# A change to a kernel

A Trainium2 kernel in Tile. Each change is traced through the code before it is run; then its result is given, and at the end why.

## The inputs

From the reference program:

~~~python
D_MODEL = 1024
BATCH = 1
SEQ = 512
DEPTH = 2
CTX_LEN = 256
GRID_W = 64
N_MIXERS = 4
D_FF = 4 * D_MODEL
NORM_EPS = 1e-6
ROPE_THETA = 10000.0
CONV_W = 4
CONV_PAD = (2, 1)
CHUNK = 64
GDN_QK_HEADS = 8
GDN_V_HEADS = 16
GDN_HEAD_DIM = 128
GDN_KEY_DIM = GDN_QK_HEADS * GDN_HEAD_DIM
GDN_VALUE_DIM = GDN_V_HEADS * GDN_HEAD_DIM
GDN_CONV_DIM = 2 * GDN_KEY_DIM + GDN_VALUE_DIM
GDN_IN_DIM = GDN_CONV_DIM + GDN_VALUE_DIM + 4 * GDN_V_HEADS
RET_HEADS = 4
RET_DK = 256
RET_DV = 512
RET_KEY_DIM = RET_HEADS * RET_DK
RET_VALUE_DIM = RET_HEADS * RET_DV
RET_IN_DIM = 2 * RET_KEY_DIM + 2 * RET_VALUE_DIM
LRU_WIDTH = 1280
LRU_BLOCKS = 10
LRU_BLOCK_W = LRU_WIDTH // LRU_BLOCKS
LRU_C = 8.0
SWA_Q_HEADS = 16
SWA_KV_HEADS = 4
SWA_GROUP = SWA_Q_HEADS // SWA_KV_HEADS
SWA_HEAD_DIM = 64
SWA_WINDOW = 128
SWA_BLOCK = 128
SWA_Q_DIM = SWA_Q_HEADS * SWA_HEAD_DIM
SWA_KV_DIM = SWA_KV_HEADS * SWA_HEAD_DIM
SWA_IN_DIM = SWA_Q_DIM + 2 * SWA_KV_DIM
~~~

The reference program's inputs, by name, type and shape:

~~~text
x: float32 [1, 512, 1024]
c: float32 [1, 1024]
ctx: float32 [1, 256, 1024]
c_ctx: float32 [1024]
norm_mix_g: float32 [2, 1024]
norm_ffn_g: float32 [2, 1024]
w_mod: float32 [2, 1024, 6144]
b_mod: float32 [2, 6144]
w_ff1: float32 [2, 1024, 4096]
w_ff2: float32 [2, 4096, 1024]
norm_out_g: float32 [1024]
gdn_w_in: float32 [1, 1024, 6208]
gdn_conv_w: float32 [1, 4, 4096]
gdn_a_log: float32 [1, 2, 16]
gdn_dt_bias: float32 [1, 2, 16]
gdn_norm_g: float32 [1, 128]
gdn_w_out: float32 [1, 2048, 1024]
ret_w_in: float32 [1, 1024, 6144]
ret_decay_logit: float32 [1, 2, 4]
ret_norm_g: float32 [1, 2048]
ret_w_out: float32 [1, 2048, 1024]
lru_w_in: float32 [0, 1024, 2560]
lru_conv_w: float32 [0, 4, 1280]
lru_conv_b: float32 [0, 1280]
lru_w_gate: float32 [0, 2, 10, 128, 256]
lru_b_gate: float32 [0, 2, 10, 256]
lru_lambda: float32 [0, 2, 1280]
lru_w_out: float32 [0, 1280, 1024]
swa_w_in: float32 [0, 1024, 1536]
swa_sink: float32 [0, 16]
swa_w_out: float32 [0, 1024, 1024]
~~~

## The kernel

This version passes the check below. Parts that the changes do not touch are left out, as marked.

~~~python
import math
import itertools
from contextlib import ExitStack
import concourse.bass as bass
import concourse.tile as tile
from concourse import mybir
from concourse.masks import make_identity
from concourse._compat import with_exitstack
F32 = mybir.dt.float32
F32R = mybir.dt.float32r
AF = mybir.ActivationFunctionType
ALU = mybir.AluOpType
PSUM = bass.MemoryType.PSUM
DRAM = bass.MemoryType.DRAM
D = 1024
NC_T = 256
NL_T = 512
T = NC_T + NL_T
NT = T // 128
DFF = 4096
EPS = 1e-6
NCH = 6
CH = 128
NEG = -1.0e30
YD = 1
PRI = 300
PS = 250
P2 = 400
ZN = (6,)
GATE = 6
SC0 = (3, 4)
RG = 2
WP = 200
ORDER0 = ((0,), (1,), (2, 3), (4, 5))
GROUPS = [(0, 1), (3, 4), (2, 5)]
class Trunk:
    def __init__(self, ctx, tc, ins, out, dbg):
        self.ctx, self.tc, self.nc = ctx, tc, tc.nc
        self.i, self.out, self.dbg = ins, out, dbg or {}
    def pool(self, es, name, bufs=1, **kw):
        if kw.get("space") is not DRAM:
            kw.setdefault("reuse_waits", "tile")
        return es.enter_context(self.tc.tile_pool(name=name, bufs=bufs, **kw))
    def split(self, hi, lo, src, scale=None):
        nc = self.nc
        if scale is None:
            nc.scalar.activation(out=hi, in_=src, func=AF.Copy)
            nc.vector.tensor_tensor(out=lo, in0=src, in1=hi.bitcast(F32), op=ALU.subtract)
        else:
            nc.scalar.activation(out=hi, in_=src, func=AF.Copy, scale=scale)
            nc.vector.scalar_tensor_tensor(
                out=lo, in0=src, scalar=scale, in1=hi.bitcast(F32), op0=ALU.mult, op1=ALU.subtract
            )
    def w_cols(self, src, parts=2):
        n = 8 // parts
        res = []
        for h in range(parts):
            raw = self.wraw.tile([128, n, 128], F32, tag="raw", name="raw")
            if callable(src):
                src(raw, h * n, n)
            else:
                self.nc.sync.dma_start(
                    out=raw, in_=src[h * n * 128:(h + 1) * n * 128].rearrange("(k p) f -> p k f", p=128))
            hl = self.whl.tile([128, 2, n, 128], F32R, tag="hl", name="hl")
            self.split(hl[:, 0], hl[:, 1], raw)
            res.append(hl)
        return lambda a, k: res[k // n][:, a, k % n, :]
    def w_block(self, w, row, col):
        raw = self.wraw.tile([128, 2, 512], F32, tag="raw", name="raw")
        self.nc.sync.dma_start(
            out=raw, in_=w[row:row + 256, col:col + 512].rearrange("(k p) f -> p k f", p=128))
        hl = self.whl.tile([128, 2, 2, 512], F32R, tag="hl", name="hl")
        self.split(hl[:, 0], hl[:, 1], raw)
        return hl
    def gemm_t(self, ps, w, xt, t0, n):
        nc = self.nc
        for k in range(8):
            for i, (a, b) in enumerate(((0, 0), (0, 1), (1, 0))):
                nc.tensor.matmul(
                    ps, lhsT=w(a, k), rhs=xt[:, b, k, t0:t0 + n],
                    start=(k == 0 and i == 0), stop=(k == 7 and i == 2))
    def setup(self):
# ... lines 83 to 85 left out
        self.ident = self.const.tile([128, 128], F32, name="ident")
        make_identity(nc, self.ident)
        self.ones = self.const.tile([128, 2], F32, name="ones")
        nc.vector.memset(self.ones, 1.0)
        self.mhalf = self.const.tile([128, 1], F32, name="mhalf")
        nc.vector.memset(self.mhalf, -0.5)
        self.onr = self.const.tile([128, 128], F32R, name="onr")
        nc.vector.tensor_copy(self.onr, self.ones[:, 0:1].to_broadcast([128, 128]))
        self.cst = self.const.tile([128, 16], F32, name="cst")
        self.modd = self.dram.tile([2, 2, 6 * D], F32, name="modd")
        self.xd = [self.dram.tile([T, D], F32, name=f"xd{n}") for n in range(2)]
        self.strips = self.dram.tile([4, 128, 896 + 640], F32, name="strips")
        self.xt = self.const.tile([128, 2, 8, T], F32R, name="xt")
    def rsq(self, out, in_):
        self.nc.gpsimd.tensor_tensor(
            out=out, in0=in_, in1=self.mhalf[:in_.shape[0]].to_broadcast(list(in_.shape)), op=ALU.pow
        )
    def mod_start(self, mp, pps, tag):
        nc = self.nc
        crow = mp.tile([16, 128], F32, name="crow")
        nc.sync.dma_start(out=crow[0:8], in_=self.i["c"].rearrange("o (k p) -> (o k) p", p=128))
        nc.sync.dma_start(out=crow[8:16], in_=self.i["c_ctx"].rearrange("(k p) -> k p", p=128))
        cs = mp.tile([40, 128], F32, name="cs")
# ... lines 109 to 111 left out
        ps = pps.tile([128, 40], F32, tag=tag, name="cps")
        nc.tensor.transpose(ps, cs, self.ident[:40, :40])
        nc.vector.tensor_copy(self.cst, ps[:, 0:16])
        col = mp.tile([128, 3, 8], F32, name="col")
# ... lines 116 to 118 left out
    def mod_cols(self, mp, pps, tags, col, xr):
        nc = self.nc
        vec = mp.tile([128, 2, 8, 2], F32, name="vec")
        for q in range(4):
            for ch in (1, 0):
                raw = mp.tile([128, 8, 256], F32, tag="mraw", name="mraw", bufs=4)
# ... lines 125 to 127 left out
                pr = pps.tile([2, 256], F32, tag=tags[ch], name="mps")
                for k in range(8):
                    nc.tensor.matmul(pr, lhsT=self.cst[:, k:16:8], rhs=raw[:, k], start=(k == 0), stop=(k == 7))
                row = mp.tile([2, 256], F32, tag="mrow", name="mrow", bufs=2)
                nc.scalar.activation(out=row, in_=pr, func=AF.Copy)
                ps = pps.tile([128, 2, 2], F32, tag="pp", name="mtps")
# ... lines 134 to 161 left out
    def mod_part(self, mp, pps, ptag, l, ch, n, n_v, nk, eng=None, rb=1):
# ... lines 163 to 165 left out
        accs = [mp.tile([128, 256], F32, tag=f"ma{v}", name=f"ma{v}") for v in range(n_v)]
        for f in range(8 // nk):
            raw = mp.tile([128, nk, 256], F32, tag="mraw", name="mraw", bufs=rb)
# ... lines 169 to 183 left out
        for v in range(n_v):
            hl = mp.tile([128, 2, 256], F32R, tag=f"mhl{v}", name="mhl")
# ... lines 186 to 189 left out
        for v in range(n_v):
            hl = hls[v]
            ps = pps.tile([128, 256], F32, tag=ptag, name="mps2")
# ... lines 193 to 195 left out
            m = mp.tile([128, 256], F32, tag=f"ma{v}", name="mb")[0:1]
# ... lines 197 to 199 left out
    def mod_rows(self, mp, pps, ptag, l, ch, n):
        nc = self.nc
        col = ch * D + n * 128
        m = mp.tile([2, 128], F32, tag="mrow", name="mrow")
        nc.sync.dma_start(out=m, in_=self.i["b_mod"][l:l + 1, col:col + 128].partition_broadcast(2))
        raw = mp.tile([128, 8, 128], F32, tag="mraw", name="mraw")
        nc.sync.dma_start(out=raw, in_=self.i["w_mod"][l, :, col:col + 128].rearrange("(k p) f -> p k f", p=128))
        yield
        ps = pps.tile([128, 128], F32, tag=ptag, name="mps2")
# ... lines 209 to 217 left out
    def bcast(self, pool, tag, ap, bufs=None):
        t = pool.tile([128, D], F32, tag=tag, name=tag, **({"bufs": bufs} if bufs else {}))
        self.nc.sync.dma_start(out=t, in_=ap.partition_broadcast(128))
        return t
    def norm_vecs(self, pool, l, g, sh, sc, n_v):
        nc = self.nc
        gb = self.bcast(pool, "gb", g)
        res = []
        for v in range(n_v):
            a = self.bcast(pool, f"nsc{v}", self.modd[l, v, sc * D:(sc + 1) * D])
            nc.vector.scalar_tensor_tensor(out=a, in0=a, scalar=1.0, in1=gb, op0=ALU.add, op1=ALU.mult)
            b = pool.tile([128, 8], F32, tag=f"nsh{v}", name="nsh")
            nc.sync.dma_start(out=b, in_=self.modd[l, v, sh * D:(sh + 1) * D].rearrange("(k p) -> p k", p=128))
            res.append((a, b))
        return res
    def norm_stat(self, pool, x):
        nc = self.nc
        junk = pool.tile([128, D], F32, tag="njunk", name="njunk")
        ms = pool.tile([128, 1], F32, tag="nms", name="nms", bufs=4)
        nc.scalar.activation(out=junk, in_=x, func=AF.Square, accum_out=ms)
        r = pool.tile([128, 1], F32, tag="nr", name="nr", bufs=4)
        nc.vector.tensor_scalar(out=r, in0=ms, scalar1=1.0 / D, scalar2=EPS, op0=ALU.mult, op1=ALU.add)
        self.rsq(r, r)
        return r, junk
    def norm_t(self, pool, pps, ptag, x, vec, t0, r=None):
# ... lines 243 to 245 left out
        else:
            xn = pool.tile([128, D], F32, tag="njunk", name="njunk")
        nc.vector.scalar_tensor_tensor(out=xn, in0=x, scalar=r, in1=vec[0], op0=ALU.mult, op1=ALU.mult)
        for half in range(2):
            ps = pps.tile([128, 4, 128], F32, tag=ptag, name="nps")
# ... lines 251 to 258 left out
    def src_x(self, t):
        if t < 2:
            return self.i["ctx"][0, t * 128:(t + 1) * 128, :]
        return self.i["x"][0, (t - 2) * 128:(t - 1) * 128, :]
    def layer0_mix(self):
# ... lines 264 to 268 left out
        psk = self.pool(es_a, "psk", space=PSUM)
        self.wraw = self.pool(es_a, "wraw0", bufs=2)
        self.whl = self.pool(es_a, "whl0", bufs=3)
        keep = self.pool(es_a, "keep")
        with ExitStack() as es:
# ... lines 274 to 277 left out
            raw = mpool.tile([128, 8, T], F32, name="xraw")
            def x_tile(t):
                x = npool.tile([128, D], F32, tag="x0", name="x0", bufs=3)
# ... lines 281 to 283 left out
                for half in range(2):
                    ps = psk.tile([128, 4, 128], F32, tag=("uo0", "uo1")[half], name="nps")
# ... lines 286 to 301 left out
        scan = self.pool(es_a, "scan")
        prep = self.pool(es_b, "prep")
        self.yd = self.dram.tile([16, 128, T], F32, name="yd")
        self.zd = self.dram.tile([16, 128, T], F32, name="zd")
        zs = iter(range(16))
        def fill_z():
            h = next(zs, None)
            if h is not None:
                self.z_tile(h, prep)
        st = [{} for _ in range(8)]
# ... lines 312 to 394 left out
    def gemm_pair(self, w):
        pl = self.psg.tile([128, 512], F32, tag="gl", name="gl", bufs=2)
        self.gemm_t(pl, w, self.xt, NC_T, NL_T)
        pc = self.psg.tile([128, 256], F32, tag=self.gc[0], name="gc", bufs=self.gc[1])
        self.gemm_t(pc, w, self.xt, 0, NC_T)
        return ((pl, NC_T, NL_T), (pc, 0, NC_T))
    def z_tile(self, h, prep):
        nc = self.nc
        w = self.w_cols(self.i["gdn_w_in"][0][:, 4096 + h * 128:4096 + (h + 1) * 128])
        zs = prep.tile([128, T], F32, tag="acc", name="zs", bufs=2)
        for ps, t0, n in self.gemm_pair(w):
            nc.scalar.activation(out=zs[:, t0:t0 + n], in_=ps, func=AF.Silu)
        nc.sync.dma_start(out=self.zd[h], in_=zs)
    def gdn_globals(self, keep, psk):
        nc = self.nc
        self.cw = keep.tile([128, 128], F32, name="cw")
        self.ng = keep.tile([128, 1], F32, name="ng")
        nc.sync.dma_start(out=self.ng, in_=self.i["gdn_norm_g"].rearrange("o p -> p o"))
        self.gs = keep.tile([128, 4, 16, NCH], F32, name="gs")
        self.eg = keep.tile([128, 2, 16, NCH], F32, name="eg")
        self.egl = keep.tile([128, 2, 16, NCH], F32, name="egl")
        self.gt = keep.tile([128, 2, 16, NCH], F32, name="gt")
        self.mask = keep.tile([128, 2, CH], F32, name="mask")
        self.gd = self.dram.tile([2, 16, T], F32, name="gd")
        gld = self.dram.tile([2, 16, NCH], F32, name="gld")
        with ExitStack() as es:
            gp = self.pool(es, "gp")
            cwr = gp.tile([128, 128], F32, name="cwr")
            nc.sync.dma_start(out=cwr, in_=self.i["gdn_conv_w"][0].rearrange("w (t p) -> (w t) p", p=128))
            ps = psk.tile([128, 128], F32, tag="pp", name="cwps")
            nc.tensor.transpose(ps, cwr, self.ident)
            nc.vector.tensor_copy(self.cw, ps)
            nc.vector.memset(self.mask, 0.0)
            m = self.mask
            nc.gpsimd.affine_select(
                out=m[:, 0, :], in_=m[:, 0, :], pattern=[[1, CH]], compare_op=ALU.is_ge, fill=NEG,
                base=0, channel_multiplier=-1,
            )
            nc.gpsimd.affine_select(
                out=m[:, 1, :], in_=m[:, 1, :], pattern=[[-1, CH]], compare_op=ALU.is_ge, fill=NEG,
                base=0, channel_multiplier=1,
            )
            def load_ab(raw, k0, n):
                nc.vector.memset(raw, 0.0)
                for d in range(2):
                    for ab in range(2):
                        c0 = 6144 + d * 32 + ab * 16
                        o0 = ab * 64 + d * 32
                        nc.sync.dma_start(
                            out=raw[:, :, o0:o0 + 16],
                            in_=self.i["gdn_w_in"][0, k0 * 128:(k0 + n) * 128, c0:c0 + 16].rearrange(
                                "(k p) f -> p k f", p=128))
            segs = self.gemm_pair(self.w_cols(load_ab))
            dtb = gp.tile([64, 1], F32, name="dtb")
            na = gp.tile([64, 1], F32, name="na")
            nc.vector.memset(dtb, 0.0)
            nc.vector.memset(na, 0.0)
            for d in range(2):
                nc.sync.dma_start(
                    out=dtb[d * 32:d * 32 + 16], in_=self.i["gdn_dt_bias"][0, d:d + 1].rearrange("o p -> p o"))
                nc.sync.dma_start(
                    out=na[d * 32:d * 32 + 16], in_=self.i["gdn_a_log"][0, d:d + 1].rearrange("o p -> p o"))
            nc.scalar.activation(out=na, in_=na, func=AF.Exp)
            nc.vector.tensor_scalar_mul(na, na, -1.0)
            gb = gp.tile([128, T], F32, name="gb")
            xa = gp.tile([64, T], F32, name="xa")
            for ps, t0, n in segs:
                nc.scalar.activation(out=gb[64:128, t0:t0 + n], in_=ps[64:128], func=AF.Sigmoid)
                nc.vector.tensor_scalar(
                    out=xa[:, t0:t0 + n], in0=ps[0:64], scalar1=dtb, scalar2=None, op0=ALU.add)
            e = gp.tile([64, T], F32, name="e")
            nc.scalar.activation(out=e, in_=xa, func=AF.Abs)
            nc.scalar.activation(out=e, in_=e, func=AF.Exp, scale=-1.0)
            nc.vector.tensor_scalar_add(e, e, 1.0)
            nc.scalar.activation(out=e, in_=e, func=AF.Ln)
            nc.vector.scalar_tensor_tensor(out=xa, in0=xa, scalar=0.0, in1=e, op0=ALU.max, op1=ALU.add)
            nc.vector.tensor_scalar(out=xa, in0=xa, scalar1=na, scalar2=None, op0=ALU.mult)
            cm = gp.tile([64, T], F32, name="cm")
# ... lines 473 to 482 left out
            gl = gp.tile([64, NCH], F32, name="gl")
# ... lines 484 to 487 left out
            glb = gp.tile([128, 2, 16, NCH], F32, name="glb")
            nc.sync.dma_start(out=glb, in_=gld.partition_broadcast(128))
            nc.scalar.activation(out=self.gt, in_=glb, func=AF.Exp)
            for tg in range(2):
                ps = psk.tile([128, 3, 128], F32, tag="pp", name="gtps")
                for t in range(3):
                    nc.tensor.transpose(
                        ps[:, t, :], gb[:, (tg * 3 + t) * 128:(tg * 3 + t + 1) * 128], self.ident)
                for q in range(4):
                    nc.vector.tensor_scalar_mul(
                        self.gs[:, q, :, tg * 3:tg * 3 + 3].rearrange("p r t -> p t r"),
                        ps[:, :, q * 32:q * 32 + 16], 1.0 if q < 2 else -1.0)
            nc.vector.tensor_tensor(out=self.egl, in0=glb, in1=self.gs[:, 0:2], op=ALU.subtract)
            nc.scalar.activation(out=self.egl, in_=self.egl, func=AF.Exp)
            nc.scalar.activation(out=self.eg, in_=self.gs[:, 0:2], func=AF.Exp)
    def gdn_buffers(self, keep):
        nc = self.nc
        self.qkd = [[keep.tile([128, 2 * NCH, CH], F32, name=f"qkd{d}{n}") for d in range(2)] for n in range(2)]
        self.tt = [[keep.tile([128, 2 * NCH, CH], F32, name=f"tt{d}{n}") for d in range(2)] for n in range(2)]
        self.v64 = keep.tile([128, 2 * NCH, 64], F32, name="v64")
        self.u = keep.tile([128, 1024], F32, name="u")
        for t in self.tt[0] + [self.v64, self.u] + self.tt[1]:
            nc.gpsimd.memset(t, 0.0)
        self.ud = [self.dram.tile([2, 2 * NCH, 4, 32, 32], F32, name=f"ud{n}") for n in range(2)]
        self.vd = [self.dram.tile([2, 2 * NCH, 4, 32, 32], F32, name=f"vd{n}") for n in range(2)]
    def conv_tile(self, prep, tile_i):
# ... lines 514 to 517 left out
        acc = prep.tile([128, T], F32, tag="acc", name="acc", bufs=2)
        for ps, t0, n in segs:
# ... lines 520 to 526 left out
    def gdn_s1(self, p, st, psk, scan, prep):
        nc = self.nc
        kq = scan.tile([128, NCH, 2 * CH], F32, tag="kq", name="kq", bufs=3)
# ... lines 530 to 536 left out
        ps = psk.tile([128, 2, NCH], F32, tag="pp", name="ssps")
        for hf in range(2):
            sq = prep.tile([128, 3, 2, CH], F32, tag="acc", name="sq", bufs=2)
# ... lines 540 to 546 left out
        ssk = prep.tile([128, NCH], F32, tag="ssk", name="ssk")
        sg = scan.tile([128, NCH], F32, tag="sg", name="sg", bufs=3)
        nc.vector.tensor_scalar_add(ssk, ps[:, 0], EPS)
        nc.vector.tensor_scalar(
            out=sg, in0=ps[:, 1], scalar1=128.0 * EPS, scalar2=EPS + 128.0 * EPS * EPS, op0=ALU.mult, op1=ALU.add)
        rk = prep.tile([128, NCH], F32, tag="rk", name="rk")
        self.rsq(rk, ssk)
        nk = scan.tile([128, NCH], F32, tag="nk", name="nk", bufs=3)
        nc.vector.scalar_tensor_tensor(out=nk, in0=ssk, scalar=-1.0, in1=rk, op0=ALU.mult, op1=ALU.mult)
        nc.gpsimd.tensor_tensor(out=rk, in0=rk, in1=rk, op=ALU.mult)
        w = prep.tile([128, 2, 2, NCH], F32, tag="w", name="w", bufs=2)
        we = scan.tile([128, 2, 2, NCH], F32, tag="we", name="we", bufs=3)
        hs = slice(2 * p, 2 * p + 2)
        for d in range(2):
            nc.gpsimd.tensor_tensor(
                out=w[:, d], in0=self.gs[:, 2 + d, hs], in1=rk.unsqueeze(1).to_broadcast([128, 2, NCH]), op=ALU.mult)
            nc.gpsimd.tensor_tensor(out=we[:, d], in0=w[:, d], in1=self.egl[:, d, hs], op=ALU.mult)
        st.update(sg=sg, nk=nk, we=we, w=w)
    def gdn_sv(self, p, st, prep):
        vt = prep.tile([128, 2, T], F32, tag="vt", name="vt")
        st["vt"] = vt
        for h in range(2):
            acc = self.conv_tile(prep, 16 + 2 * p + h)
            self.nc.scalar.activation(out=vt[:, h], in_=acc, func=AF.Silu)
            yield
    def gdn_bt(self, p, st, prep):
        nc = self.nc
        w = st["w"]
        bt = st["bt"] = []
        shape = [128, 2 * NCH, CH]
        for d in range(2):
            e = prep.tile(shape, F32, tag=f"e{d}", name=f"e{d}")
            for h in range(2):
                nc.sync.dma_start(
                    out=e[:, h * NCH:(h + 1) * NCH].rearrange("p c i -> p (c i)"),
                    in_=self.gd[d, 2 * p + h].partition_broadcast(128))
            g = self.gs[:, d, 2 * p:2 * p + 2].rearrange("p h c -> p (h c)")
            nc.gpsimd.tensor_tensor(out=e, in0=e, in1=g.unsqueeze(2).to_broadcast(shape), op=ALU.subtract)
            nc.gpsimd.tensor_tensor(
                out=e, in0=e, in1=self.mask[:, d].unsqueeze(1).to_broadcast(shape), op=ALU.add)
            nc.scalar.activation(out=e, in_=e, func=AF.Exp)
            wd = w[:, d].rearrange("p h c -> p (h c)")
            nc.gpsimd.tensor_tensor(out=e, in0=e, in1=wd.unsqueeze(2).to_broadcast(shape), op=ALU.mult)
            bt.append(e)
    def gdn_s2(self, p, st, psk, scan, prep, tags=("pp",)):
        nc = self.nc
        kq, bt = st["kq"], st["bt"]
        qkd, tts = self.qkd[p % 2], self.tt[p % 2]
        st.update(qkd=qkd, tts=tts)
        for g in range(3):
            ps = psk.tile([128, 2, 2 * CH], F32, tag=tags[g % len(tags)], name="kkps")
            for c in range(2):
                cc = 2 * g + c
                nc.tensor.matmul(ps[:, c, :], lhsT=kq[:, cc, 0:CH], rhs=kq[:, cc], start=True, stop=True)
            for d in range(2):
                e = bt[d].rearrange("p (h c) i -> p h c i", h=2)[:, :, 2 * g:2 * g + 2]
                o = qkd[d].rearrange("p (h c) i -> p h c i", h=2)[:, :, 2 * g:2 * g + 2]
                shape = [128, 2, 2, CH]
                nc.vector.tensor_tensor(
                    out=o, in0=ps[:, :, CH:2 * CH].unsqueeze(1).to_broadcast(shape), in1=e, op=ALU.mult)
                nc.vector.tensor_tensor(
                    out=e, in0=ps[:, :, 0:CH].unsqueeze(1).to_broadcast(shape), in1=e, op=ALU.mult)
            yield
        btt = prep.tile([128, 2 * NCH, 32], F32, tag="b32", name="btt", bufs=2)
        gsl = [slice(g * 32, (g + 1) * 32) for g in range(4)]
        off32 = prep.tile([128, 2 * NCH, 32], F32, tag="off32", name="off32")
        off64 = prep.tile([128, 2 * NCH, 64], F32, tag="off64", name="off64")
        st.update(off32=off32, off64=off64)
        for g in range(4):
            nc.vector.transpose(btt[gsl[g]], bt[1][gsl[g], :, gsl[g]])
        ud = self.ud[p % 2]
        for d in range(2):
            for g in range(4):
                nc.sync.dma_start(
                    out=ud[d, :, g].rearrange("c r q -> r c q"),
                    in_=bt[0][gsl[g], :, gsl[g]] if d == 0 else btt[gsl[g]])
        for d in range(2):
            nc.gpsimd.tensor_copy(
                off64[d * 64:(d + 1) * 64], bt[d][d * 64:(d + 1) * 64, :, (1 - d) * 64:(2 - d) * 64])
            for a in range(2):
                nc.gpsimd.tensor_copy(off32[gsl[2 * a + d]], bt[d][gsl[2 * a + d], :, gsl[2 * a + 1 - d]])
        u = self.u
        for d in range(2):
            nc.sync.dma_start(
                out=u[d * 64:d * 64 + 48], in_=ud[d].rearrange("c g r q -> (c g) (r q)"))
        u = u[0:112]
        nc.gpsimd.memset(u[:, 0:1024:33], 1.0)
        u3 = u.rearrange("p (r q) -> p r q", q=32)
        yield
        for c in range(30, 0, -1):
            n = 31 - c
            tmp = prep.tile([128, 256], F32, tag="tmp", name="tmp")
            t3 = tmp[0:112, 0:c * n].rearrange("p (r q) -> p r q", q=n)
            nc.vector.tensor_tensor(
                out=t3, in0=u3[:, 0:c, c:c + 1].to_broadcast([112, c, n]),
                in1=u3[:, c:c + 1, c + 1:32].to_broadcast([112, c, n]), op=ALU.mult)
            nc.vector.tensor_tensor(
                out=u3[:, 0:c, c + 1:32], in0=u3[:, 0:c, c + 1:32], in1=t3, op=ALU.add)
            if c % 2 == 0:
                yield
    def gdn_iv(self, p, st, psk, prep, tags=("pp",), gate=None):
# ... lines 648 to 650 left out
        N = 2 * NCH
# ... lines 652 to 658 left out
        v32 = prep.tile([128, N, 32], F32, tag="b32", name="v32", bufs=2)
        xd = prep.tile([128, N, 32], F32, tag="b32", name="xdg", bufs=2)
# ... lines 661 to 672 left out
        ps = psk.tile([128, N, 32], F32, tag=next(tags), name="ivps")
# ... lines 674 to 677 left out
        pc = prep.tile([128, N, 32], F32, tag="b32", name="pc", bufs=2)
        nc.scalar.activation(out=pc, in_=ps, func=AF.Copy)
        yield
        px = psk.tile([128, N, 32], F32, tag=next(tags), name="ivps3")
# ... lines 682 to 687 left out
        ps = psk.tile([128, N, 32], F32, tag=next(tags), name="ivps2")
# ... lines 689 to 699 left out
        pc2 = prep.tile([128, N, 64], F32, tag="pc2", name="pc2")
        for hf in range(2):
            cs = range(hf * NCH, (hf + 1) * NCH)
            ps = psk.tile([128, NCH, 64], F32, tag=next(tags), name="ivps4")
# ... lines 704 to 713 left out
        for hf in range(2):
            cs = range(hf * NCH, (hf + 1) * NCH)
            ps = psk.tile([128, NCH, 64], F32, tag=next(tags), name="ivps5")
# ... lines 717 to 729 left out
    def gdn_kn(self, k, st, psk, scan):
        nc = self.nc
        kq, vt, nk = st["kq"], st["vt"], st["nk"]
        kn = scan.tile([128, 2, CH], F32, tag=f"kn{k}", name="kn")
        nv = scan.tile([128, 2, 2, 128], F32, tag=f"nv{k}", name="nv")
        ps = psk.tile([128, 2, CH], F32, tag="py", name="knps")
# ... lines 736 to 739 left out
        ps = psk.tile([128, 2, 2, 128], F32, tag="py", name="nvps")
# ... lines 741 to 745 left out
    def gdn_step(self, p, step, d, st, psk, scan):
# ... lines 747 to 750 left out
        kq, we, s = st["kq"], st["we"], st["s"][d]
        if not st["o"].get(c, None):
            for k, grp in enumerate(GROUPS):
                if c in grp:
                    ot = scan.tile([128, 2, 256], F32, tag=f"o{k}", name="o")
# ... lines 756 to 761 left out
        bank = psk.tile([128, 512], F32, tag=f"kk{d}", name=f"kk{d}")
        seen = c in st["seen"]
        st["seen"].add(c)
        qs = None
        if s is not None:
            nc.tensor.matmul(bank[:, 0:256], lhsT=kq[:, c, 0:CH], rhs=s, start=True, stop=True)
            nc.tensor.matmul(bank[:, 256:512], lhsT=kq[:, c, CH:2 * CH], rhs=s, start=True, stop=True)
            r = scan.tile([128, 256], F32, tag=f"ru{d}", name="r")
            for h in range(2):
                nc.vector.scalar_tensor_tensor(
                    out=r[:, hv[h]], in0=bank[:, hv[h]], scalar=self.eg[:, d, 2 * p + h, c:c + 1],
                    in1=nv[:, hv[h]], op0=ALU.mult, op1=ALU.add)
            qs = scan.tile([128, 256], F32, tag=f"un{d}", name="qs") if seen else o
            for h in range(2):
                nc.scalar.activation(
                    out=qs[:, hv[h]], in_=bank[:, 256 + h * 128:384 + h * 128], func=AF.Copy,
                    scale=self.eg[:, d, 2 * p + h, c:c + 1])
            if seen:
                nc.gpsimd.tensor_tensor(out=o, in0=o, in1=qs, op=ALU.add)
        else:
            r = nv
        uo = psk.tile([128, 512], F32, tag=f"uo{d}", name=f"uo{d}")
# ... lines 784 to 786 left out
        if not last:
            und = scan.tile([128, 256], F32, tag=f"ru{d}", name="und")
# ... lines 789 to 791 left out
        un = scan.tile([128, 256], F32, tag=f"un{d}", name="un")
        self.mark["ACT"] = nc.scalar.activation(out=un, in_=uo[:, 0:256], func=AF.Copy).ins
        if not last:
            mm = nc.tensor.matmul(bank[:, 0:256], lhsT=kn, rhs=und, start=True, stop=True)
            self.mark["PE"] = mm.ins
            if s is None:
                s = st["s"][d] = scan.tile([128, 256], F32, tag=f"s{d}", name="s")
# ... lines 799 to 812 left out
    def gdn_y(self, p, k, st, psk, scan, prep):
        nc = self.nc
        o, sg = st["o", k].rearrange("p c (h e) -> p c h e", h=2), st["sg"]
        ms = prep.tile([128, 2, 2], F32, tag="ms", name="ms", bufs=2)
        y = prep.tile([128, 2, 2, CH], F32, tag="y", name="y")
# ... lines 818 to 827 left out
    def gdn_y2(self, p, k, st, psk, gate):
# ... lines 829 to 835 left out
        ps = psk.tile([128, 2, 2, CH], F32, tag="py", name="yps")
# ... lines 837 to 844 left out
    def tail_pools(self, es, whl=5, raw=2):
        self.wraw = self.pool(es, "wraw", bufs=raw)
        self.whl = self.pool(es, "whl", bufs=whl)
    def proj(self, acc, pss, lhs, w, row, tiles, first, done=None, job=lambda: None, gate=None):
        nc = self.nc
        hls = {}
        def one(t, hf):
            ps = pss.tile([128, 512], F32, tag="n", name="pn")
# ... lines 853 to 859 left out
            if done is not None:
                pool, vecs = gate
                g = pool.tile([128, 512], F32, tag="gtmp", name="gtmp", bufs=2)
# ... lines 863 to 883 left out
    def residual(self, pool, acc, t, gate, src):
        nc = self.nc
        x = pool.tile([128, D], F32, tag="rx", name="rx", bufs=2)
        nc.sync.dma_start(out=x, in_=src)
        a = acc[:, t]
        nc.vector.tensor_tensor(out=a, in0=a, in1=gate, op=ALU.mult)
        nc.gpsimd.tensor_tensor(out=a, in0=a, in1=x, op=ALU.add)
    def after(self, *engines):
        es = ExitStack()
        for e in engines:
            es.enter_context(self.tc.issue_after(self.mark[e]))
        return es
    def gates(self, rp, l, ch, n_v):
        return [self.bcast(rp, f"gate{v}", self.modd[l, v, ch * D:(ch + 1) * D]) for v in range(n_v)]
    def end_pools(self, es, l, ch, n_v, vec_args):
        rp = self.pool(es, "rp")
        gates = self.gates(rp, l, ch, n_v)
        vecs = self.norm_vecs(rp, *vec_args) if vec_args else None
        return rp, gates, vecs
    def out0(self):
        nc = self.nc
        with ExitStack() as es:
            big = self.pool(es, "o0acc")
            acc = big.tile([128, NT, D], F32, name="o0acc")
# ... lines 908 to 912 left out
            def done(t):
                rp, gates, vecs = end
                nc.sync.dma_start(out=self.xd[0][t * 128:(t + 1) * 128, :], in_=acc[:, t])
                self.norm_t(rp, psn, "t", acc[:, t], vecs[1 if t < 2 else 0], t * 128)
            for g in range(4):
                yhs = []
                for k in range(4):
                    yt = big.tile([128, T], F32, tag="yt", name="yt", bufs=2)
                    zt = big.tile([128, T], F32, tag="zt", name="zt", bufs=2)
# ... lines 922 to 924 left out
                    yh = big.tile([128, 2, T], F32R, tag="yh", name="yh", bufs=5)
# ... lines 926 to 936 left out
    def ffn(self, l, xs, xo):
        nc, xt = self.nc, self.xt
        tiles = [2, 3, 4, 5, 0, 1] if l == 0 else [2, 3, 4, 5]
        with ExitStack() as es:
            big = self.pool(es, f"f{l}big")
            acc = big.tile([128, NT, D], F32, name=f"facc{l}")
# ... lines 943 to 955 left out
            def done(t):
                x = acc[:, t]
                if l == 0:
                    nc.sync.dma_start(out=xo[t * 128:(t + 1) * 128, :], in_=x)
                    self.norm_t(rp, psn, "t", x, vecs[1 if t < 2 else 0], t * 128)
                else:
                    r, _ = self.norm_stat(rp, x)
                    nc.vector.scalar_tensor_tensor(out=x, in0=x, scalar=r, in1=og, op0=ALU.mult, op1=ALU.mult)
                    nc.sync.dma_start(out=self.out[0, (t - 2) * 128:(t - 1) * 128, :], in_=x)
            for b in range(8):
# ... lines 966 to 969 left out
                def square(segs):
                    h = hp.tile([128, 2, T], F32R, tag="h", name="fh", bufs=5)
                    for ps, t0, n in segs:
                        r = hp.tile([128, 512], F32, tag="r", name="fr", bufs=2)[:, 0:n]
                        nc.scalar.activation(out=r, in_=ps, func=AF.Relu)
                        self.mark["ACT"] = nc.scalar.activation(out=h[:, 0, t0:t0 + n], in_=r, func=AF.Square).ins
                        nc.vector.tensor_tensor(out=r, in0=r, in1=r, op=ALU.mult)
                        self.mark["DVE"] = nc.vector.tensor_tensor(
                            out=h[:, 1, t0:t0 + n], in0=r, in1=h[:, 0, t0:t0 + n].bitcast(F32),
                            op=ALU.subtract).ins
                    hs.append(h)
                begun = []
                for f in range(4):
# ... lines 983 to 987 left out
                    else:
                        pl = psg.tile([128, 512], F32, tag="gl", name="gl", bufs=2)
# ... lines 990 to 1026 left out
    def layer1_mix(self, xs, xo):
        nc, xt = self.nc, self.xt
        with ExitStack() as es:
            late = self.pool(es, "rlate")
            acc = late.tile([128, 4, D], F32, name="racc")
            self.ro = [late.tile([128, 512], F32, name=f"ro{n}") for n in range(4)]
# ... lines 1033 to 1036 left out
            gcol = big.tile([128, 16], F32, name="gcol")
            gr = big.tile([16, 128], F32, name="gr")
            nc.sync.dma_start(out=gr, in_=self.i["ret_norm_g"].rearrange("o (t p) -> (o t) p", p=128))
            ps = pss.tile([128, 16], F32, tag="n", name="gps")
# ... lines 1041 to 1045 left out
            cosb = hp.tile([128, 512], F32, name="cosb")
            sinb = hp.tile([128, 512], F32, name="sinb")
# ... lines 1048 to 1051 left out
                def __getitem__(_, ix):
                    return accv[ix[1]][:, ix[2]] if len(ix) == 3 else accv[ix[1]]
            end = {}
            def fin():
                es_q.close()
                rp, gates, vecs = self.end_pools(es_v, 1, 2, 1, (1, self.i["norm_ffn_g"][1], 3, 4, 1))
                for t in (2, 3, 4, 5):
                    self.residual(rp, Acc(), t, gates[0], xs[t * 128:(t + 1) * 128, :])
                def done(t):
                    nc.sync.dma_start(out=xo[t * 128:(t + 1) * 128, :], in_=accv[t])
                    self.norm_t(rp, psg, "g", accv[t], vecs[0], t * 128)
                return done, (rp, gates)
# ... lines 1064 to 1066 left out
    def ret_strips(self, sp):
        nc = self.nc
        strips = self.strips
        lg = sp.tile([128, 8], F32, name="lg")
        e = sp.tile([128, 8], F32, name="lge")
# ... lines 1072 to 1079 left out
        for o0, w in [(n * 224, 224) for n in range(4)] + [(896, 320), (896 + 320, 320)]:
            dl = sp.tile([128, 320], F32, tag="dl", name="dl")[:, 0:w]
            dp = sp.tile([128, 320], F32, tag="dp", name="dp")[:, 0:w]
            dn = sp.tile([128, 320], F32, tag="dn", name="dn")[:, 0:w]
# ... lines 1084 to 1094 left out
            for h in range(4):
                a = sp.tile([128, 320], F32, tag="sa", name="sa", bufs=2)[:, 0:w]
                b = sp.tile([128, 320], F32, tag="sb", name="sb")[:, 0:w]
# ... lines 1098 to 1106 left out
    def ret_qk(self, col, psg, hp, cosb, sinb, tag, with_ctx):
        nc, xt = self.nc, self.xt
        src = self.i["ret_w_in"][0][:, col:col + 256].rearrange("(k p) (b a f) -> a b p k f", p=128, b=2, a=2)
        out = hp.tile([128, 2, 2, T if with_ctx else 512], F32R, tag=tag, name=tag)
        l0 = NC_T if with_ctx else 0
        pl = []
        for a in range(2):
            def load(raw, k0, n):
                for b in range(2):
                    nc.sync.dma_start(out=raw[:, :, b * 64:(b + 1) * 64], in_=src[a, b])
            with self.tc.high_priority(WP) if col == 0 else ExitStack():
                w = self.w_cols(load, 1)
            p = psg.tile([128, 512], F32, tag="g", name="rl")
            self.gemm_t(p, w, xt, NC_T, NL_T)
            pl.append(p)
            if with_ctx:
                q = psg.tile([128, 512], F32, tag="g", name="rc")
                self.gemm_t(q[:, 0:NC_T], w, xt, 0, NC_T)
                self.split(out[:, 0, a, 0:NC_T], out[:, 1, a, 0:NC_T], q[:, 0:NC_T])
        for a in range(2):
            m = hp.tile([128, 512], F32, tag="t2", name="rm", bufs=4)
            m2 = hp.tile([128, 512], F32, tag="t2", name="rm2", bufs=4)
# ... lines 1129 to 1133 left out
    def ret_head(self, h, psg, pss, vp, hp, cosb, sinb, gcol, acc, fin):
        nc, xt = self.nc, self.xt
        w = self.i["ret_w_in"][0]
        st = hp.tile([128, 1536], F32, tag="st", name="st")
# ... lines 1138 to 1140 left out
        v = vp.tile([128, 2, 6, 512], F32R, tag="rv", name="rv")
        hls = [self.w_block(w, n * 256, 2048 + h * 512) for n in range(4)]
        def nat(ps, t):
            for kk in range(8):
                for n, (a, b) in enumerate(((0, 0), (1, 0), (0, 1))):
                    nc.tensor.matmul(
                        ps, lhsT=xt[:, a, kk, t * 128:(t + 1) * 128], rhs=hls[kk // 2][:, b, kk % 2],
                        start=(kk == 0 and n == 0), stop=(kk == 7 and n == 2))
        def score(jt):
            ps = psg.tile([128, 512], F32, tag="g", name="sc")
# ... lines 1151 to 1156 left out
            pf = hp.tile([128, 512], F32, tag="t2", name="pf", bufs=4)
            nc.vector.tensor_tensor(out=pf, in0=ps, in1=st[:, o0:o0 + 512], op=ALU.mult)
            pt = hp.tile([128, 2, 512], F32R, tag="pt", name="pt", bufs=2)
# ... lines 1160 to 1162 left out
        for t in range(NT):
            ps = pss.tile([128, 512], F32, tag="n", name="rvp")
# ... lines 1165 to 1168 left out
        pvs = [pss.tile([128, 512], F32, tag="n", name="pv") for _ in range(4)]
# ... lines 1170 to 1178 left out
        for it in range(4):
            o = self.ro[it]
            st6 = vp.tile([128, 6], F32, tag="st6", name="st6", bufs=2)
            mv = vp.tile([128, 2], F32, tag="mv", name="mv", bufs=2)
            nc.vector.bn_stats(out=st6, in_=pvs[it])
            nc.vector.bn_aggr(out=mv, in_=st6)
            r = vp.tile([128, 1], F32, tag="rr", name="rr", bufs=2)
# ... lines 1186 to 1192 left out
        yt = vp.tile([128, 2, 4, 512], F32R, tag="rv", name="ryt")
        for it in range(4):
            ps = (psg if it < RG else pss).tile([128, 512], F32, tag="g" if it < RG else "n", name="rgp")
            nat(ps, it + 2)
            g = vp.tile([128, 512], F32, tag="rgs", name="rgs")
            nc.scalar.activation(out=g, in_=ps, func=AF.Silu)
            nc.vector.tensor_tensor(out=os_[it], in0=os_[it], in1=g, op=ALU.mult)
            ps = psg.tile([128, 4, 128], F32, tag="g", name="rtp")
# ... lines 1201 to 1209 left out
    def run(self):
        self.setup()
        self.layer0_mix()
        self.es_gdn.close()
        self.out0()
        self.ffn(0, self.xd[0], self.xd[1])
        self.layer1_mix(self.xd[1], self.xd[0])
        self.ffn(1, self.xd[0], None)
@with_exitstack
def trunk_kernel(ctx, tc, *aps):
    names = _INS + ["rope_cos", "rope_sin"]
    Trunk(ctx, tc, dict(zip(names, aps[:-1])), aps[-1], None).run()
_INS = [
# ... lines 1223 to 1226 left out
def _rope_tables():
    import numpy as np
    t = np.arange(NL_T)
    nf = 64
    inv = (10000.0 ** (-np.arange(nf, dtype=np.float32) / np.float32(nf))).astype(np.float32)
    row = (t // 64).astype(np.float32)
    col = (t % 64).astype(np.float32)
    ang = np.concatenate([inv[:, None] * row[None], inv[:, None] * col[None]], axis=0).astype(np.float32)
    return np.cos(ang).astype(np.float32), np.sin(ang).astype(np.float32)
def kernel(**inputs):
# ... lines 1237 to 1244 left out
    for n, a in host.items():
        arrays[f"in_{n}"] = a
        aps.append(nc.dram_tensor(f"in_{n}", a.shape, mybir.dt.from_np(a.dtype), kind="ExternalInput").ap())
    out = nc.dram_tensor("out_0", (1, NL_T, D), F32, kind="ExternalOutput").ap()
# ... lines 1249 to 1253 left out
~~~

## The check

Each version is built for the chip and then run in the instruction-level simulator with its race detector on. The run must end, and the outputs must be finite and agree with the reference within bounds. A version can fail by a data race, a semaphore race, a deadlock, NaN or inf, wrong values, a read of memory that it has not written, or a refusal by the build. The simulator fills memory that was never written with NaN and refuses most reads of bytes that still belong to an earlier tile. Tile gives a tile its slot at its first write; tiles of one tag take their slots in the order in which the code first writes them, while other ready work may be reordered; a deadlock over slots is found when the kernel is built.

## Change 1, to the kernel above

~~~diff
--- before.py
+++ after.py
@@ -21,6 +21,7 @@
 EPS = 1e-6
 NCH = 6
 CH = 128
+BIG = 1.0e30
 NEG = -1.0e30
 YD = 1
 PRI = 300
@@ -410,11 +411,11 @@
         self.cw = keep.tile([128, 128], F32, name="cw")
         self.ng = keep.tile([128, 1], F32, name="ng")
         nc.sync.dma_start(out=self.ng, in_=self.i["gdn_norm_g"].rearrange("o p -> p o"))
-        self.gs = keep.tile([128, 4, 16, NCH], F32, name="gs")
         self.eg = keep.tile([128, 2, 16, NCH], F32, name="eg")
         self.egl = keep.tile([128, 2, 16, NCH], F32, name="egl")
         self.gt = keep.tile([128, 2, 16, NCH], F32, name="gt")
         self.mask = keep.tile([128, 2, CH], F32, name="mask")
+        self.lnb = keep.tile([128, 2, 16, NCH], F32, name="lnb")
         self.gd = self.dram.tile([2, 16, T], F32, name="gd")
         gld = self.dram.tile([2, 16, NCH], F32, name="gld")
         with ExitStack() as es:
@@ -424,14 +425,14 @@
             ps = psk.tile([128, 128], F32, tag="pp", name="cwps")
             nc.tensor.transpose(ps, cwr, self.ident)
             nc.vector.tensor_copy(self.cw, ps)
-            nc.vector.memset(self.mask, 0.0)
+            nc.vector.memset(self.mask, 1.0)
             m = self.mask
             nc.gpsimd.affine_select(
-                out=m[:, 0, :], in_=m[:, 0, :], pattern=[[1, CH]], compare_op=ALU.is_ge, fill=NEG,
+                out=m[:, 0, :], in_=m[:, 0, :], pattern=[[1, CH]], compare_op=ALU.is_ge, fill=0.0,
                 base=0, channel_multiplier=-1,
             )
             nc.gpsimd.affine_select(
-                out=m[:, 1, :], in_=m[:, 1, :], pattern=[[-1, CH]], compare_op=ALU.is_ge, fill=NEG,
+                out=m[:, 1, :], in_=m[:, 1, :], pattern=[[-1, CH]], compare_op=ALU.is_ge, fill=0.0,
                 base=0, channel_multiplier=1,
             )
             def load_ab(raw, k0, n):
@@ -445,7 +446,10 @@
                             in_=self.i["gdn_w_in"][0, k0 * 128:(k0 + n) * 128, c0:c0 + 16].rearrange(
                                 "(k p) f -> p k f", p=128))
             segs = self.gemm_pair(self.w_cols(load_ab))
-            dtb = gp.tile([64, 1], F32, name="dtb")
+            dtb = gp.tile([128, 1], F32, name="dtb")
+            sgn = gp.tile([128, 1], F32, name="sgn")
+            nc.vector.memset(sgn[0:64], 1.0)
+            nc.vector.memset(sgn[64:128], -1.0)
             na = gp.tile([64, 1], F32, name="na")
             nc.vector.memset(dtb, 0.0)
             nc.vector.memset(na, 0.0)
@@ -456,19 +460,20 @@
                     out=na[d * 32:d * 32 + 16], in_=self.i["gdn_a_log"][0, d:d + 1].rearrange("o p -> p o"))
             nc.scalar.activation(out=na, in_=na, func=AF.Exp)
             nc.vector.tensor_scalar_mul(na, na, -1.0)
+            gs = gp.tile([128, 4, 16, NCH], F32, name="gs")
             gb = gp.tile([128, T], F32, name="gb")
-            xa = gp.tile([64, T], F32, name="xa")
+            xa = gp.tile([128, T], F32, name="xa")
             for ps, t0, n in segs:
                 nc.scalar.activation(out=gb[64:128, t0:t0 + n], in_=ps[64:128], func=AF.Sigmoid)
                 nc.vector.tensor_scalar(
-                    out=xa[:, t0:t0 + n], in0=ps[0:64], scalar1=dtb, scalar2=None, op0=ALU.add)
-            e = gp.tile([64, T], F32, name="e")
+                    out=xa[:, t0:t0 + n], in0=ps, scalar1=sgn, scalar2=dtb, op0=ALU.mult, op1=ALU.add)
+            e = gp.tile([128, T], F32, name="e")
             nc.scalar.activation(out=e, in_=xa, func=AF.Abs)
             nc.scalar.activation(out=e, in_=e, func=AF.Exp, scale=-1.0)
             nc.vector.tensor_scalar_add(e, e, 1.0)
             nc.scalar.activation(out=e, in_=e, func=AF.Ln)
             nc.vector.scalar_tensor_tensor(out=xa, in0=xa, scalar=0.0, in1=e, op0=ALU.max, op1=ALU.add)
-            nc.vector.tensor_scalar(out=xa, in0=xa, scalar1=na, scalar2=None, op0=ALU.mult)
+            nc.vector.tensor_scalar(out=xa[0:64], in0=xa[0:64], scalar1=na, scalar2=None, op0=ALU.mult)
             cm = gp.tile([64, T], F32, name="cm")
             nc.vector.memset(cm, 1.0)
             nc.vector.memset(cm[0:32, 0:T:CH], 0.0)
@@ -495,11 +500,21 @@
                         ps[:, t, :], gb[:, (tg * 3 + t) * 128:(tg * 3 + t + 1) * 128], self.ident)
                 for q in range(4):
                     nc.vector.tensor_scalar_mul(
-                        self.gs[:, q, :, tg * 3:tg * 3 + 3].rearrange("p r t -> p t r"),
-                        ps[:, :, q * 32:q * 32 + 16], 1.0 if q < 2 else -1.0)
-            nc.vector.tensor_tensor(out=self.egl, in0=glb, in1=self.gs[:, 0:2], op=ALU.subtract)
+                        gs[:, q, :, tg * 3:tg * 3 + 3].rearrange("p r t -> p t r"),
+                        ps[:, :, q * 32:q * 32 + 16], 1.0)
+                ps = psk.tile([128, 3, 64], F32, tag="py", name="lbps")
+                for t in range(3):
+                    nc.tensor.transpose(
+                        ps[:, t, :], xa[64:128, (tg * 3 + t) * 128:(tg * 3 + t + 1) * 128], self.ident[64:128, 64:128])
+                for d in range(2):
+                    nc.vector.tensor_scalar_mul(
+                        self.lnb[:, d, :, tg * 3:tg * 3 + 3].rearrange("p r t -> p t r"),
+                        ps[:, :, d * 32:d * 32 + 16], -1.0)
+            nc.vector.tensor_tensor(out=self.egl, in0=glb, in1=gs[:, 0:2], op=ALU.subtract)
             nc.scalar.activation(out=self.egl, in_=self.egl, func=AF.Exp)
-            nc.scalar.activation(out=self.eg, in_=self.gs[:, 0:2], func=AF.Exp)
+            nc.vector.tensor_tensor(out=self.egl, in0=self.egl, in1=gs[:, 2:4], op=ALU.mult)
+            nc.scalar.activation(out=self.eg, in_=gs[:, 0:2], func=AF.Exp)
+            nc.vector.tensor_tensor(out=self.lnb, in0=self.lnb, in1=gs[:, 0:2], op=ALU.subtract)
     def gdn_buffers(self, keep):
         nc = self.nc
         self.qkd = [[keep.tile([128, 2 * NCH, CH], F32, name=f"qkd{d}{n}") for d in range(2)] for n in range(2)]
@@ -544,7 +559,7 @@
                     nc.tensor.matmul(
                         ps[:, a, hf * 3 + c:hf * 3 + c + 1], lhsT=sq[:, c, a], rhs=self.ones[:, 0:1],
                         start=True, stop=True)
-        ssk = prep.tile([128, NCH], F32, tag="ssk", name="ssk")
+        ssk = prep.tile([128, NCH], F32, tag="ssk", name="ssk", bufs=2)
         sg = scan.tile([128, NCH], F32, tag="sg", name="sg", bufs=3)
         nc.vector.tensor_scalar_add(ssk, ps[:, 0], EPS)
         nc.vector.tensor_scalar(
@@ -554,14 +569,12 @@
         nk = scan.tile([128, NCH], F32, tag="nk", name="nk", bufs=3)
         nc.vector.scalar_tensor_tensor(out=nk, in0=ssk, scalar=-1.0, in1=rk, op0=ALU.mult, op1=ALU.mult)
         nc.gpsimd.tensor_tensor(out=rk, in0=rk, in1=rk, op=ALU.mult)
-        w = prep.tile([128, 2, 2, NCH], F32, tag="w", name="w", bufs=2)
         we = scan.tile([128, 2, 2, NCH], F32, tag="we", name="we", bufs=3)
-        hs = slice(2 * p, 2 * p + 2)
         for d in range(2):
             nc.gpsimd.tensor_tensor(
-                out=w[:, d], in0=self.gs[:, 2 + d, hs], in1=rk.unsqueeze(1).to_broadcast([128, 2, NCH]), op=ALU.mult)
-            nc.gpsimd.tensor_tensor(out=we[:, d], in0=w[:, d], in1=self.egl[:, d, hs], op=ALU.mult)
-        st.update(sg=sg, nk=nk, we=we, w=w)
+                out=we[:, d], in0=self.egl[:, d, 2 * p:2 * p + 2], in1=rk.unsqueeze(1).to_broadcast([128, 2, NCH]),
+                op=ALU.mult)
+        st.update(sg=sg, nk=nk, we=we, ssk=ssk)
     def gdn_sv(self, p, st, prep):
         vt = prep.tile([128, 2, T], F32, tag="vt", name="vt")
         st["vt"] = vt
@@ -571,22 +584,23 @@
             yield
     def gdn_bt(self, p, st, prep):
         nc = self.nc
-        w = st["w"]
         bt = st["bt"] = []
-        shape = [128, 2 * NCH, CH]
+        lw = prep.tile([128, 2, 2, NCH], F32, tag="lw", name="lw")
+        lk = prep.tile([128, NCH], F32, tag="lk", name="lk")
+        hs = slice(2 * p, 2 * p + 2)
+        nc.scalar.activation(out=lk, in_=st["ssk"], func=AF.Ln)
         for d in range(2):
-            e = prep.tile(shape, F32, tag=f"e{d}", name=f"e{d}")
+            nc.gpsimd.tensor_tensor(
+                out=lw[:, d], in0=self.lnb[:, d, hs], in1=lk.unsqueeze(1).to_broadcast([128, 2, NCH]), op=ALU.subtract)
+        for d in range(2):
+            e = prep.tile([128, 2 * NCH, CH], F32, tag=f"e{d}", name=f"e{d}")
             for h in range(2):
                 nc.sync.dma_start(
                     out=e[:, h * NCH:(h + 1) * NCH].rearrange("p c i -> p (c i)"),
                     in_=self.gd[d, 2 * p + h].partition_broadcast(128))
-            g = self.gs[:, d, 2 * p:2 * p + 2].rearrange("p h c -> p (h c)")
-            nc.gpsimd.tensor_tensor(out=e, in0=e, in1=g.unsqueeze(2).to_broadcast(shape), op=ALU.subtract)
-            nc.gpsimd.tensor_tensor(
-                out=e, in0=e, in1=self.mask[:, d].unsqueeze(1).to_broadcast(shape), op=ALU.add)
-            nc.scalar.activation(out=e, in_=e, func=AF.Exp)
-            wd = w[:, d].rearrange("p h c -> p (h c)")
-            nc.gpsimd.tensor_tensor(out=e, in0=e, in1=wd.unsqueeze(2).to_broadcast(shape), op=ALU.mult)
+                for c in range(NCH):
+                    nc.scalar.activation(
+                        out=e[:, h * NCH + c], in_=e[:, h * NCH + c], func=AF.Exp, bias=lw[:, d, h, c:c + 1])
             bt.append(e)
     def gdn_s2(self, p, st, psk, scan, prep, tags=("pp",)):
         nc = self.nc
@@ -599,11 +613,16 @@
                 cc = 2 * g + c
                 nc.tensor.matmul(ps[:, c, :], lhsT=kq[:, cc, 0:CH], rhs=kq[:, cc], start=True, stop=True)
             for d in range(2):
+                qm = prep.tile([128, 2 * CH], F32, tag="tmp", name="qm")
+                nc.vector.tensor_tensor(
+                    out=qm.rearrange("p (c i) -> p c i", c=2), in0=ps[:, :, CH:2 * CH],
+                    in1=self.mask[:, d].unsqueeze(1).to_broadcast([128, 2, CH]), op=ALU.mult)
                 e = bt[d].rearrange("p (h c) i -> p h c i", h=2)[:, :, 2 * g:2 * g + 2]
-                o = qkd[d].rearrange("p (h c) i -> p h c i", h=2)[:, :, 2 * g:2 * g + 2]
                 shape = [128, 2, 2, CH]
-                nc.vector.tensor_tensor(
-                    out=o, in0=ps[:, :, CH:2 * CH].unsqueeze(1).to_broadcast(shape), in1=e, op=ALU.mult)
+                flat = lambda t: t.rearrange("p (h c) i -> p h (c i)", h=2)[:, :, 2 * g * CH:2 * (g + 1) * CH]
+                nc.vector.scalar_tensor_tensor(
+                    out=flat(qkd[d]), in0=flat(bt[d]), scalar=BIG,
+                    in1=qm.unsqueeze(1).to_broadcast([128, 2, 2 * CH]), op0=ALU.min, op1=ALU.mult)
                 nc.vector.tensor_tensor(
                     out=e, in0=ps[:, :, 0:CH].unsqueeze(1).to_broadcast(shape), in1=e, op=ALU.mult)
             yield
@@ -630,8 +649,10 @@
             nc.sync.dma_start(
                 out=u[d * 64:d * 64 + 48], in_=ud[d].rearrange("c g r q -> (c g) (r q)"))
         u = u[0:112]
-        nc.gpsimd.memset(u[:, 0:1024:33], 1.0)
         u3 = u.rearrange("p (r q) -> p r q", q=32)
+        nc.gpsimd.affine_select(
+            out=u3, in_=u3, pattern=[[-1, 32], [1, 32]], compare_op=ALU.is_ge, fill=0.0, base=-1, channel_multiplier=0)
+        nc.gpsimd.memset(u[:, 0:1024:33], -1.0)
         yield
         for c in range(30, 0, -1):
             n = 31 - c
@@ -641,7 +662,7 @@
                 out=t3, in0=u3[:, 0:c, c:c + 1].to_broadcast([112, c, n]),
                 in1=u3[:, c:c + 1, c + 1:32].to_broadcast([112, c, n]), op=ALU.mult)
             nc.vector.tensor_tensor(
-                out=u3[:, 0:c, c + 1:32], in0=u3[:, 0:c, c + 1:32], in1=t3, op=ALU.add)
+                out=u3[:, 0:c, c + 1:32], in0=u3[:, 0:c, c + 1:32], in1=t3, op=ALU.subtract)
             if c % 2 == 0:
                 yield
     def gdn_iv(self, p, st, psk, prep, tags=("pp",), gate=None):
@@ -771,7 +792,7 @@
                 nc.vector.scalar_tensor_tensor(
                     out=r[:, hv[h]], in0=bank[:, hv[h]], scalar=self.eg[:, d, 2 * p + h, c:c + 1],
                     in1=nv[:, hv[h]], op0=ALU.mult, op1=ALU.add)
-            qs = scan.tile([128, 256], F32, tag=f"un{d}", name="qs") if seen else o
+            qs = scan.tile([128, 256], F32, tag="qs", name="qs") if seen else o
             for h in range(2):
                 nc.scalar.activation(
                     out=qs[:, hv[h]], in_=bank[:, 256 + h * 128:384 + h * 128], func=AF.Copy,
~~~

### Trace

1. Hunks in order.
- a. New constant `BIG = 1.0e30`.
- b. `self.gs` leaves `keep`; `self.lnb` [128,2,16,6] joins it.
- c. `mask` becomes 1/0 instead of 0/NEG.
- d. `dtb`, `xa`, `e` grow to 128 partitions; new `sgn`; local `gs` in `gp`; the `na` multiply covers `xa[0:64]` only.
- e. `gs` copies all use +1.0; new PSUM tile `lbps` (tag "py", [128,3,64]); `lnb` written; `egl` multiplied by `gs[:, 2:4]`.
- f. `ssk` gets bufs=2 and enters `st`; `w` removed; `we = egl * rk`.
- g. `gdn_bt`: new `lw`, `lk`; the mask add is removed; Exp runs per chunk with `bias=lw`.
- h. `gdn_s2`: new `qm` (tag "tmp"); `qkd = min(bt, BIG) * qm`; the in-place multiply of `e` stays.
- i. `affine_select` on `u3`; diagonal becomes -1.0; the loop subtracts.
- j. `qs` moves to tag "qs".

2. Hunks b, d: writers before readers. The printed readers of `self.gs` (globals, s1, bt) are all rewritten; `gdn_iv`, `gdn_kn` and parts of `gdn_step` are left out. `gs` is written for tg=0 (chunks 0:3) and tg=1 (3:6), q=0..3, before the `egl` line reads it. `dtb` is memset over 128 partitions, `sgn` in two halves. `tensor_scalar(in0=ps, scalar1=sgn, scalar2=dtb)` has one PSUM tensor input and two fp32 pointer scalars. The Trainium skill's page "DVE: scalar operands, raw-bit mode, write accounting and state across instructions" requires the two scalars to share a dtype, and they do. `gemm_t` writes all 128 partitions of `ps`. Rows 64:128 of `xa` become softplus(-b) = -ln sigmoid(b). Each read here has its writer.

3. Hunk e: the new transpose. The input `xa[64:128, 128 columns]` and the identity `ident[64:128, 64:128]` both start at partition 64. The output is 128 partitions × 64 columns, 3·64·4 = 768 B, inside one 2 KiB bank. All three transposes into `lbps` use the same row tile, and `gtps` is a different tile under tag "pp". Columns d·32..d·32+16 correspond to rows 64+d·32, matching `o0 = ab * 64 + d * 32`. So `lnb` = ln β, then ln β − g_j after the last subtract. Tag "py" already holds `nvps` at 2048 B, so no bank is added.

4. Hunk f: signs. Old `w` = −β·rk², old `we` = −β·rk²·egl. New `we` = +β·exp(gl − g)·rk². New `bt` = exp(g_i − g_j + ln β − ln ssk), positive, where the old was negative. Both flip together. For the inversion, M = I − A becomes −M: diagonal −1, off-diagonal +A, and the update u −= (−a)(−b) equals −(u + ab). The result is the negated inverse, which can cancel the flips; the consumers are left out. `ssk` now lives until `gdn_bt` reads it, as `w` did with bufs=2, and it receives bufs=2. The slot count matches the old lifetime.

5. Hunk g: the argument of Exp. The old code read `e - g`, then added `self.mask` with `fill=NEG`, then took Exp, so the masked triangle became exactly 0. The new code takes Exp of `gd[i] + lw[j]` over the whole 128×128 block. `cm` zeroes the running sum at each chunk start (`cm[0:32, 0:T:CH]`), so g is a cumulative sum of −exp(a_log)·softplus(·) ≤ 0 within 128 tokens; the scan itself is left out. For d=0, `mask[:,0]` keeps i − j ≥ 0, where g_i − g_j ≤ 0. For i < j the argument is positive: at j=127, i=0 it is the sum of 127 decay magnitudes plus ln β − ln ssk.

6. Does it overflow? fp32 overflows at an argument near 88.7. That needs a mean decay of about 0.7 per token, plus a margin for the bias term, in any one of 2×16 heads and 6 chunks. The draws of `gdn_a_log` and `gdn_dt_bias` are not printed. The code itself expects very large values: `scalar=BIG, op0=ALU.min` exists only to cap `bt` before it meets the zero of `qm`. With 32 head-directions and data-dependent softplus, at least one head passing 0.7 is likely. The Trainium skill does not say what ScalarE's Exp returns for a finite argument above that range. An inf or a value near 3.4e38 then lands in `e{d}`.

7. Hunk h, run by hand. For g=0, d=0: `qm` = qk·mask for chunks 0,1; `flat` takes columns 0:256 of each h; g=2 takes 512:768. Shapes are [128,2,256] on all three operands, both SBUF inputs start at partition 0. min(inf, 1e30)·0 = 0, so `qkd` is finite. The next line, `e = ps[:, :, 0:CH] * e`, has no clamp and no mask: the masked triangle becomes ±inf, or NaN where kk is 0. Even a saturated finite value overflows once |kk| > 1. This non-finite value is written to `bt`.

8. Where the masked triangle travels. `nc.vector.transpose(btt...)` reads diagonal 32×32 blocks of `bt[1]`, both triangles. The DMAs carry them to `ud` and into `u`. Within a 32-block the span is at most 31 tokens, so overflow there needs 2.9 per token, less likely. `off64` for d=0 reads rows 0:64, columns 64:128 (i > j, valid); for d=1 rows 64:128, columns 0:64 (valid). `off32` for d=0, a=0 reads rows 0:32, columns 32:64, valid. The new `affine_select` keeps q − r − 1 ≥ 0 and fills 0.0, replacing rather than multiplying, so `u3` is clean after it. The outputs may therefore stay finite, while `bt` itself holds inf on the way, and it is read whole by the `min` instruction and the in-place multiply. Any read of `bt` in `gdn_iv` is left out.

9. Hunk i: ordering and coverage. `affine_select` reads `u[0:112]`; rows 48:64 are not written by the DMAs but by the memset in `gdn_buffers`, and are rewritten on each p. It and the following memset touch the same partitions of one tile, a dependency Tile tracks. From p=1 on, rows 48:64 hold diagonal −1 and zeros above, finite.

10. Tag "tmp": `qm` is 256 fp32, the size of `tmp`. Each `qm` is written, read by the next VectorE instruction and released before the next write of the tag; each `tmp` likewise between yields. One slot suffices.

11. Hunk j and space. `qs` is written by ScalarE, read by GpSimd, released; it is shared over d with no holder across steps. It adds 1 KiB per buffer to `scan`. `keep` loses 1536 B and gains 768 B; `lw`, `lk` and the second `ssk` are under 200 B. Growth is small and the total cannot be formed.

12. Weighing. No race, slot cycle, unwritten read or illegal operand was found. The fault met first is the unmasked Exp in `gdn_bt`, whose masked triangle likely overflows, followed by the unclamped multiply by kk. It depends on the input magnitudes, which are not printed. If Exp stays finite, or intermediate infs are tolerated, the `min` and the `affine_select` keep the outputs clean and the version passes. A sign mismatch in the unseen consumers ranks third. The forecast is inf on the way.

Verdict before the run: it produces NaN or inf (chance of passing: 40 in 100).

### Result

The version produced NaN or inf.

~~~text
NonfiniteError: dt.float32@e0_798_set:[[1536, 128], [1, 128]]_acted has 7402 nonfinite elements, 45.17822265625%
~~~

## Trying a fix

Steps 5 and 6 found it: `e0` is the d=0 tile of `gdn_bt`, and the pattern [[1536, 128], [1, 128]] is one chunk written by the unmasked Exp. Its 7402 nonfinite elements fit inside the 8128 masked ones. The exponent needs a cap before Exp.

~~~diff
--- before.py
+++ after.py
@@ -600,6 +600,8 @@
                     in_=self.gd[d, 2 * p + h].partition_broadcast(128))
                 for c in range(NCH):
-                    nc.scalar.activation(
-                        out=e[:, h * NCH + c], in_=e[:, h * NCH + c], func=AF.Exp, bias=lw[:, d, h, c:c + 1])
+                    nc.vector.tensor_scalar(
+                        out=e[:, h * NCH + c], in0=e[:, h * NCH + c], scalar1=lw[:, d, h, c:c + 1], scalar2=30.0,
+                        op0=ALU.add, op1=ALU.min)
+                    nc.scalar.activation(out=e[:, h * NCH + c], in_=e[:, h * NCH + c], func=AF.Exp)
             bt.append(e)
     def gdn_s2(self, p, st, psk, scan, prep, tags=("pp",)):
~~~

A kept argument is at most -ln(EPS), about 13.8, so the cap of 30 leaves it alone; masked entries stay near 1e13, finite after the product with kk, and `qm` and `affine_select` zero them. No tile is added. Risks that remain: a left-out line that reads the masked triangle of `bt`, a sign in the left-out consumers, and the rounding of ln β − g − ln ssk where g is large, which the first fault may have hidden. Chance of passing: 80 in 100.

The patched version passed the check.

The run confirms that a cap before Exp closes the fault and that the signs agree. It does not show how much rounding ln β − g − ln ssk costs; the patched version was not run on a chip. The patch cures the fault. It gives up the add fused into Exp and puts 24 VectorE instructions into `gdn_bt`. "`qm` and `affine_select` zero them" holds for `qkd` and `u`; `e` keeps them, finite. `scalar=BIG` now clamps nothing.

## Why change 1 failed

The deciding rule comes from the message (`_acted`): a non-finite output of a ScalarE activation stops the run, so the later `op0=ALU.min` clamp is not reached. Before the change, the add of `self.mask` with `fill=NEG` ahead of Exp protected these lines.

Harm on a chip is unsettled (not run). Of the printed readers, the in-place multiply by kk leaves the triangle non-finite in `e`; the others clamp it, skip it, or copy blocks of it into `u`, where `fill=0.0` replaces it. `gdn_iv` is left out.

The trace in hindsight. The forecast was right. Step 5 decided it by finding Exp applied without the mask and a positive argument for i < j; step 12 ranked that Exp first. One estimate is off: step 8 called overflow inside a 32-block less likely, but the four diagonal blocks hold 4·496 = 1984 masked elements and only 8128 − 7402 = 726 of the whole triangle stayed finite, so at least 1258 of them overflowed in that chunk. Step 6 rested on a guess about unprinted input draws; the count shows decay far above 0.7 per token in that chunk. The result settles that an intermediate inf stops the run at the Exp itself, before step 7's multiply, which the patched version keeps unmasked on a bounded `e`. Steps 4 and 8 rested on left-out consumers. The patched version leaves the `u3` and `we` lines as the change wrote them and passes, so the sign mismatch ranked third is not there.

To carry over. When a change moves a causal mask from before an Exp to after it, compute the Exp argument in the masked triangle and check that it is bounded before the activation; a clamp on the result comes after the inf has been written.
